# A change to a kernel

A Trainium2 kernel in raw Bass. Each change is traced through the code before it is run; then its result is given, and at the end why.

## The inputs

From the reference program:

~~~python
D_MODEL = 2048
BATCH = 1
SEQ = 256
DEPTH = 2
D_MIX = D_MODEL
RET_HEADS = 4
RET_DIM = D_MIX // 4
RET_HEAD_DIM = RET_DIM // RET_HEADS
RET_CHUNK = 128
ROPE_BASE = 10000.0
HG_HEADS = 4
HG_DIM = D_MIX // 4
HG_HEAD_DIM = HG_DIM // HG_HEADS
HG_CHUNK = 64
M_DIM = D_MIX - RET_DIM - HG_DIM
M_HEAD_DIM = 64
M_HEADS = M_DIM // M_HEAD_DIM
M_GROUPS = 2
M_STATE = 128
M_CONV = 4
M_CHUNK = 128
M_CONV_DIM = M_DIM + 2 * M_GROUPS * M_STATE
D_FF = 4 * D_MODEL
DEEPNORM_ALPHA = (2 * DEPTH) ** 0.25
DEEPNORM_BETA = (8 * DEPTH) ** -0.25
LN_EPS = 1e-5
RMS_EPS = 1e-6
N_ADA = 6
IN_SPLITS = (RET_DIM, RET_DIM, RET_DIM, RET_DIM,
             HG_DIM, HG_DIM, HG_DIM, HG_DIM,
             M_DIM, M_CONV_DIM, M_HEADS)
IN_COLS = 4 * RET_DIM + 4 * HG_DIM + M_DIM + M_CONV_DIM + M_HEADS
kernel_name = "hymba_style_ret_hgrn2_ssd_deepnorm_adaln"
_drawn_inputs = setup_inputs
def setup_inputs(seed: int = 0) -> dict:
    key = jax.random.key(seed)
    ks = jax.random.split(key, 20)
    f32 = jnp.float32
    nrm = lambda k, shp, s: jax.random.normal(k, shp, f32) * s
    dt0 = jnp.exp(jax.random.uniform(ks[12], (DEPTH, M_HEADS), f32, math.log(1e-3), math.log(1e-1)))
    return {
        "x": nrm(ks[0], (BATCH, SEQ, D_MODEL), 1.0),
        "c": nrm(ks[1], (BATCH, D_MODEL), 1.0),
        "positions": jnp.tile(jnp.arange(SEQ, dtype=jnp.int32)[None], (BATCH, 1)),
        "lb_logits": nrm(ks[2], (DEPTH, HG_DIM), 0.1),
        "w_in": nrm(ks[3], (DEPTH, D_MODEL, IN_COLS), D_MODEL ** -0.5),
        "w_out": nrm(ks[4], (DEPTH, D_MIX, D_MODEL), D_MIX ** -0.5 * DEEPNORM_BETA),
        "w_ada": nrm(ks[5], (DEPTH, D_MODEL, N_ADA * D_MODEL), 0.3 * D_MODEL ** -0.5),
        "b_ada": nrm(ks[6], (DEPTH, N_ADA * D_MODEL), 0.02),
        "ln_g": 1.0 + nrm(ks[7], (DEPTH, 2, D_MODEL), 0.02),
        "ln_b": nrm(ks[8], (DEPTH, 2, D_MODEL), 0.02),
        "hg_norm_w": 1.0 + nrm(ks[9], (DEPTH, HG_DIM), 0.02),
        "m_conv_w": nrm(ks[10], (DEPTH, M_CONV, M_CONV_DIM), M_CONV ** -0.5),
        "m_conv_b": nrm(ks[11], (DEPTH, M_CONV_DIM), 0.02),
        "m_dt_bias": dt0 + jnp.log(-jnp.expm1(-dt0)),
        "m_a_log": jnp.log(jax.random.uniform(ks[13], (DEPTH, M_HEADS), f32, 1.0, 16.0)),
        "m_d": 1.0 + nrm(ks[14], (DEPTH, M_HEADS), 0.02),
        "m_norm_w": 1.0 + nrm(ks[15], (DEPTH, M_DIM), 0.02),
        "w1": nrm(ks[16], (DEPTH, D_MODEL, D_FF), D_MODEL ** -0.5),
        "w2": nrm(ks[17], (DEPTH, D_FF, D_MODEL), D_FF ** -0.5 * DEEPNORM_BETA),
    }
def setup_inputs(seed=0):
    import zlib
    import numpy as np
    out = dict(_drawn_inputs(seed))
    spreads = {}
    factors = {'lb_logits': 5.962, 'hg_norm_w': 8.0, 'm_conv_b': 5.687, 'm_d': 8.0, 'm_norm_w': 7.327}
    for name, (base, spread) in spreads.items():
        noise = np.random.default_rng([zlib.crc32(name.encode()), seed]).standard_normal(out[name].shape)
        drawn = base * np.exp(spread * noise) if base else spread * noise
        out[name] = __import__('jax').numpy.asarray(drawn.astype(out[name].dtype))
    for name, factor in factors.items():
        out[name] = (out[name] * factor).astype(out[name].dtype)
    return out
~~~

## The kernel

This version passes the check below. Parts that the changes do not touch are left out, as marked.

~~~python
import math
from contextlib import ExitStack
import numpy as np
import concourse.bass as bass
from concourse import mybir
ALU = mybir.AluOpType
ACT = mybir.ActivationFunctionType
AX = mybir.AxisListType
F32 = mybir.dt.float32
F32R = mybir.dt.float32r
BF16 = mybir.dt.bfloat16
I32 = mybir.dt.int32
ds = bass.ds
P = 128
D = 2048
SEQ = 256
DEPTH = 2
KT = D // P
DFF = 4 * D
IN_COLS = 6672
# ... lines 21 to 26 stand in the diff
NUNIT = NPASS * KT
FF0 = 9
TAIL, LAST_TAIL = 4, 6
H_AT = {0: 0, 1: 1, 2: 2, 4: 3, 6: 4, 8: 5, 10: 6, 12: 7}
RES_AT = {4: (0, 0), 5: (0, 1), 7: (1, 0), 8: (1, 1), 10: (2, 0), 11: (2, 1), 14: (3, 0), 15: (3, 1)}
BY_POOL = [[], []]
GROUPS = 4
ALPHA = (2 * DEPTH) ** 0.25
# ... lines 35 to 41 stand in the diff
ADA_AT = [{}, {}]
ADA_DUE = [{due: q for q, _, due in plan} for plan in ADA_PLAN]
for plan, at_ in zip(ADA_PLAN, ADA_AT):
# ... lines 45 to 47 left out
COL0 = [2048, 3072, 5120, 6144, 0, 1024, 4096]
OUT_ORDER = [4, 5, 6, 7, 0, 1, 2, 3] + list(range(8, 16))
# ... lines 50 to 54 left out
K_ID, K_TRI, K_DG = 0, 128, 128 + 384
# ... lines 56 to 59 left out
T_C, T_HGW, T_CB, T_MNW, T_CW, T_LB, T_LNG, T_LNB = 192, 208, 216, 240, 256, 352, 360, 408
# ... lines 61 to 84 left out
def hybrid_trunk(nc, x, c, positions, lb_logits, w_in, w_out, w_ada, b_ada, ln_g, ln_b, hg_norm_w,
                 m_conv_w, m_conv_b, m_dt_bias, m_a_log, m_d, m_norm_w, w1, w2, consts, out):
    with ExitStack() as ctx:
        place = {"at": (nc.sbuf_base + 63) // 64 * 64}
        def sb(name, shape, dt=F32, at=None):
            size = int(np.prod(shape[1:])) * (2 if dt == BF16 else 4)
            if at is None:
                at = place["at"]
                place["at"] += (size + 31) // 32 * 32
            t = nc.alloc_sbuf_tensor_at(name, shape, dt, offset=at)
            return t
        base = place["at"]
        X = sb("X", [P, 2, D])
# ... lines 98 to 102 left out
        t2l_at = place["at"]
        T2l = sb("T2l", [P, KT, SEQ], F32R)
        raw_at = place["at"]
        RAW = sb("RAW", [P, RAW_SLOTS, UW])
# ... lines 107 to 109 left out
        ACC = sb("ACC", [P, UW])
        K = sb("K", [P, K_KEEP])
# ... lines 112 to 115 left out
        PT = sb("PT", [P, 456])
        ADA = sb("ADA", [P, DEPTH * 96])
        CT = sb("CT", [P, KT])
# ... lines 119 to 123 left out
        SC = sb("SC", [P, 2, KT])
        SH = sb("SH", [P, 2, KT])
# ... lines 126 to 143 left out
        DTC = sb("DTC", [P, 2, 2, 16])
# ... lines 145 to 151 left out
        KB = 1024
        def W(name, kb, shape, dt=F32):
            return sb(name, shape, dt, at=w_at + kb * KB)
# ... lines 155 to 197 left out
        LNG = W("LNG", 8, [P, D])
        GB = W("GB", 16, [P, D])
# ... lines 200 to 210 stand in the diff
        ANG = W("ANG", 16, [P, 2, 64])
# ... lines 212 to 217 left out
        PS = ctx.enter_context(nc.psum_tensor("PS", [P, 8, 512], F32))
        PB = [PS[:, i, :] for i in range(8)]
        class Signal:
            def __init__(self, name, per=0, first=0):
                self.sem = ctx.enter_context(nc.semaphore(name))
# ... lines 223 to 229 stand in the diff
        lo_pool = Signal("lo_pool", len(BY_POOL[0]))
# ... lines 231 to 237 stand in the diff
        tail = Signal("tail", 6)
# ... lines 239 to 244 left out
        hT_tx = Signal("hT_tx", 32)
        hT_ready = Signal("hT_ready", 32)
        cols_set = Signal("cols_set", 2)
# ... lines 248 to 321 left out
        pro_in = Signal("pro_in")
        pro_x = Signal("pro_x")
        pro_T = Signal("pro_T")
        pro_pt = Signal("pro_pt")
        pro_act = Signal("pro_act")
        pro_c = Signal("pro_c")
# ... lines 328 to 333 stand in the diff
        class Order:
# ... lines 335 to 340 left out
        w_in_r = w_in.rearrange("l k n -> (l k) n")
        w_out_r = w_out.rearrange("l k n -> (l k) n")
        w_ada_r = w_ada.rearrange("l k n -> (l k) n")
# ... lines 344 to 350 left out
        ones = K[:, K_TRI + P:K_TRI + P + 1]
        ones_all = K[:, K_TRI + P:K_TRI + 2 * P]
        HG_X, HG_X1, HG_S, HG_M = [2, 5, 8, 11], [3, 6, 9, 12], [6, 9, 12, 15], [7, 10, 13, 15]
# ... lines 354 to 366 left out
        def work(p, b):
            return PB[4 * (1 - p % 2) + b]
        def split_unit(g, m):
            return m < 2 * KT and (g > 0 or m >= KT)
        def ff_pass(g, m):
            if split_unit(g, m):
                return 10 + m // 8
            return FF0 if m < KT else 12 + m // KT
# ... lines 375 to 377 left out
            return q % 12 // 2 in (2, 5)
# ... lines 379 to 395 stand in the diff
            before = sum(u <= n for u in BY_POOL[layer])
# ... lines 397 to 411 left out
        def _(sp):
            def ada_load(a):
                q, k = divmod(a, 16)
                if a >= 64 + ADR_SLOTS:
                    sp.wait_ge(ada_mac.sem, ada_added(a - ADR_SLOTS))
                row, col = ADA_SEQ[q] // 12 * D + k * P, ADA_SEQ[q] % 12 * UW
                sp.dma_start(ADR[:, adr_slot(a), :], w_ada_r[row:row + P, col:col + UW]
                             ).then_inc(ada_in[adr_slot(a)].sem, 16)
# ... lines 420 to 426 stand in the diff
                    dst = RAW[:, slot, :].rearrange("p (t n) -> p t n", t=2)
                else:
                    dst = RAW[:, slot, 0:src.shape[1]]
# ... lines 430 to 443 stand in the diff
                            src = w_out_r[ds(layer * D + OUT_ORDER[kt] * P, P), (p - 7) * UW:(p - 6) * UW]
                        raw_load(layer, n, src)
                        for a in ADA_AT[layer].get(n - ADA_LAG, ()):
                            ada_load(a)
                for g in range(GROUPS):
                    for m in range(4 * KT):
                        s, kt = divmod(m, KT)
                        n = FF0 * KT + g * 64 + m
                        if split_unit(g, m):
                            src = w1_r[ds(layer * D + m % 8 * 2 * P, 2 * P), ds(g * D + m // 8 * 512, 512)
                                       ].rearrange("(t p) n -> p t n", p=P)
                        elif s < 2:
                            src = w1_r[ds(layer * D + kt * P, P), ds(g * D + s * UW, UW)]
                        else:
                            src = w2_r[ds(layer * DFF + g * D + kt * P, P), (s - 2) * UW:(s - 1) * UW]
# ... lines 459 to 461 left out
            for i in range(8):
                r, ch = divmod(i, 4)
                sp.wait_ge(x_out.sem, i + 1)
                cols = slice(ch * 512, (ch + 1) * 512)
                sp.dma_start(out_r[:, r, cols], X[:, r, cols]).then_inc(out_done.sem, 16)
            sp.wait_ge(out_done.sem, 16 * 8)
        @block.gpsimd
        def _(pool):
            link = Order(pool, order["pool"])
            pool.memset(EPS[:, :], LN_EPS)
            pool.memset(RV[:, :], 1.0)
            pool.memset(RR[:, :], 1.0).then_inc(unit_done.sem, W_SLOTS)
            pool.memset(IDLE[:, :], 0.0)
            pool.memset(SSQ[:, :], 1.0).then_inc(ada_mac.sem, 2)
# ... lines 476 to 482 stand in the diff
            def add_y(layer, k, half):
                for b in range(4):
                    r, col = b // 2, half * UW + (b % 2) * 512
                    pool.wait_ge(gated.sem, gated.at(layer, k + b + 1))
                    xc = X[:, r, col:col + 512]
                    pool.tensor_tensor(xc, xc, Y4[:, b, :], ALU.add).then_inc(x_add.sem, 1)
# ... lines 489 to 546 left out
        def _(act):
# ... lines 548 to 565 left out
            for dst, src in ((CS[:, :], c.rearrange("b (t p) -> (b t) p", p=P)), (K[:, 0:P], consts[:, 0:P])):
                act.dma_start(dst, src).then_inc(pro_c.sem, 16)
            for dst, src in first:
                act.dma_start(dst, src).then_inc(pro_st.sem, 16)
            act.wait_ge(pro_cT.sem, 1)
            act.activation(E16[:, :], PB[0][:, 0:KT], ACT.Exp, scale=-1.0).then_inc(pro_act.sem, 1)
            for dst, src in loads:
                act.dma_start(dst, src, allow_slow_non_contiguous=True).then_inc(pro_in.sem, 16)
            act.wait_ge(pro_T.sem, 1)
            act.activation(PT[:, :], PB[1][:, 0:456], ACT.Copy).then_inc(pro_pt.sem, 1)
            act.wait_ge(pro_in.sem, 16 * 6)
# ... lines 577 to 582 left out
            def hi_split(layer, n):
                w, k = unit_width(n), raw_slot(layer, n)
                act.wait_ge(raw_in[k].sem, raw_landed(layer, n))
                act.wait_ge(unit_done.sem, unit_done.at(layer, n + 1) - W_SLOTS)
                act.activation(WH[:, wh_slot(layer, n), 0:w], RAW[:, k, 0:w], ACT.Copy).then_inc(hi_done.sem, 1)
            def t_out(tt_, src, k, dst, hi_sig, scale, bias):
                for j in range(2):
                    s = scale[:, j:j + 1] if scale is not None else 1.0
                    b = bias[:, j:j + 1] if bias is not None else 0.0
                    cols = src[:, j * SEQ:(j + 1) * SEQ]
# ... lines 593 to 599 stand in the diff
                for j in range(2):
                    if b or j:
                        act.wait_ge(xT.sem, xT.at(layer, 8 * s + b + 1))
                    kt = 2 * b + j
                    cols = x_bank(layer, s, kt)[:, j * SEQ:(j + 1) * SEQ]
                    bias, scale = SH[:, s, kt:kt + 1], SC[:, s, kt:kt + 1]
                    act.activation(HTh[:, kt, :], cols, ACT.Identity, bias=bias, scale=scale).then_inc(hT_hi.sem, 1)
                    if kt >= 4:
                        act.wait_ge(hT_ready.sem, hT_ready.at(layer, 16 * s + kt - 3))
                    act.activation(TX[:, kt % 4, :], cols, ACT.Identity, bias=bias, scale=scale
                                   ).then_inc(hT_tx.sem, 1)
# ... lines 611 to 618 left out
            def rsqrt(layer, k, cols):
                act.wait_ge(rs_in.sem, rs_in.at(layer, k))
                act.activation(RA[:, 0:cols], RV[:, 0:cols], ACT.Sqrt).then_inc(rs_act.sem, 1)
            def ln_sqrt(count, r0, r1):
                act.wait_ge(rs_in.sem, count)
                act.activation(RA[:, r0:r1], MV[:, r0:r1, 1], ACT.Sqrt, bias=EPS[:, 0:1]).then_inc(rs_act.sem, 1)
# ... lines 625 to 679 left out
            def hg_out(layer, i, p):
                h, t = divmod(i, 2)
                act.wait_ge(hg_o.sem, hg_o.at(layer, i + 1))
                o = work(p, 2)[:, 0:P]
                act.activation(LF[:, t, h * P:(h + 1) * P], o, ACT.Copy)
# ... lines 685 to 711 stand in the diff
                            act.wait_ge(hg_f.sem, hg_f.at(layer, 4))
# ... lines 713 to 726 left out
                        if (p, kt - 1) in HG_O:
                            hg_out(layer, HG_O.index((p, kt - 1)), p)
                        if p in (2, 3) and kt in HG_M and HG_M.index(kt) % 2:
                            i = (p - 2) * 4 + HG_M.index(kt)
                            act.wait_ge(hg_s.sem, hg_s.at(layer, i + 1))
                            if i > 1:
# ... lines 733 to 738 stand in the diff
                            act.activation(U[:, :, :], CV[:, :, :], ACT.Silu).then_inc(cv_act.sem, 1)
# ... lines 740 to 765 left out
                        if p == 5 and kt in M_ARG:
# ... lines 767 to 772 left out
                            for e in range(2):
                                hd = 2 * i + e
                                cb = work(5, 2 + i % 2)[:, e * SEQ:(e + 1) * SEQ]
                                act.activation(MW[:, i % 2, e, 0:SEQ], cb, ACT.Relu, scale=-1.0,
                                               bias=DTC[:, 0, 1, hd:hd + 1])
                                ins = act.activation(MW[:, i % 2, e, SEQ:384], cb[:, P:SEQ], ACT.Relu, scale=-1.0,
                                                     bias=DTC[:, 1, 1, hd:hd + 1])
# ... lines 780 to 842 left out
        def _(dve):
# ... lines 844 to 856 left out
            def ada_out(sum_count, col, bank_ap):
                dve.wait_ge(ada_sum.sem, sum_count)
                tt(ADA[:, ds(col, 8)], bank_ap[:, 0:8], PT[:, ds(col, 8)], ALU.add).then_inc(ada_cols.sem, 1)
# ... lines 860 to 867 left out
            def conditioning_out(q, p, b):
                if is_gate(q):
                    gate_out(q, p)
                elif q in turned:
# ... lines 872 to 876 left out
                    tt(ADA[:, ds(q * 8, 8)], TOTAL[:, :], PT[:, ds(q * 8, 8)], ALU.add).then_inc(ada_cols.sem, 1)
                else:
                    ada_out(ADA_POS[q] + 1, q * 8, work(p, b))
            def layer_cols(layer):
                dve.tensor_copy(cHGW[:, :], PT[:, ds(layer * 4 + T_HGW, 4)])
                dve.tensor_copy(cCB[:, :], PT[:, ds(layer * 12 + T_CB, 12)])
                dve.tensor_copy(cMNW[:, :], PT[:, ds(layer * 8 + T_MNW, 8)])
                dve.tensor_copy(cCW[:, :, :], PT[:, ds(layer * 48 + T_CW, 48)])
                dve.tensor_copy(cLB[:, :], LBT[:, ds(layer * 4, 4)])
                dve.tensor_copy(cOML[:, :], OML[:, ds(layer * 4, 4)])
                dve.tensor_copy(cMD[:, :], MD[:, ds(layer * 16, 16)])
                dve.tensor_copy(cDTB[:, :], DTB[:, ds(layer, 1)])
                dve.tensor_copy(cNA[:, :], NA[:, ds(layer, 1)])
            def tables():
                dve.wait_ge(pro_in.sem, 16 * 6)
                dve.tensor_copy(IDR[:, :], K[0:16, 0:16])
                link(dve.tensor_copy(POSF[:, :], POSI[:, :]))
                for r in range(2):
                    ins = ts(ANG[:, r, :], FREQ[:, :], POSF[:, r:r + 1], None, ALU.mult)
                dve.wait_ge(pro_pt.sem, 1)
                lb0, lb1 = PT[:, T_LB:T_LB + 4], PT[:, T_LB + 4:T_LB + 8]
                link(tt(LMX[:, :], lb0, lb1, ALU.max))
                tt(LX[:, 0:4], lb0, LMX[:, :], ALU.subtract)
                tt(LX[:, 4:8], lb1, LMX[:, :], ALU.subtract).then_inc(pro_dve.sem, 1)
                link(ts(RND[:, :, :], ANG[:, :, :], 1.0 / TWO_PI, MAGIC, ALU.mult, ALU.add))
                link(ts(RND[:, :, :], RND[:, :, :], MAGIC, None, ALU.subtract))
                for part in (C1, C2, C3):
                    link(stt(ANG[:, :, :], RND[:, :, :], -part, ANG[:, :, :], ALU.mult, ALU.add))
                ts(ANG[:, :, :], ANG[:, :, :], 3.1415925, -3.1415925, ALU.min, ALU.max).then_inc(pro_dve.sem, 1)
            def tables_end():
                dve.wait_ge(pro_act.sem, 5)
                ts(NA[:, :], AL[:, :], -1.0, None, ALU.mult)
                link(tt(LMX[:, :], LX[:, 0:4], LX[:, 4:8], ALU.add))
                link(dve.reciprocal(LMX[:, :], LMX[:, :]))
                dve.memset(LBT[:, 0:4], 0.0)
                link(tt(LBT[:, 4:8], LX[:, 4:8], LMX[:, :], ALU.mult))
                ts(OML[:, :], LBT[:, :], -1.0, 1.0, ALU.mult, ALU.add)
                link(tt(S2[:, :, :], S2[:, :, :], S2[:, :, :], ALU.mult))
                link(ts(COS[:, :, :], S2[:, :, :], -2.0, 1.0, ALU.mult, ALU.add))
            dve.wait_ge(pro_act.sem, 1)
# ... lines 917 to 944 stand in the diff
                tt(WL[:, k, 0:w], RAW[:, k, 0:w], WH[:, wh_slot(layer, n), 0:w].bitcast(F32),
                   ALU.subtract).then_inc(lo_done.sem, 1)
# ... lines 947 to 949 left out
            def h_lo(layer, s, b):
                for kt in (2 * b, 2 * b + 1):
                    t_lo(TX, hT_tx, hT_tx.at(layer, 16 * s + kt + 1), kt, HTh[:, kt, :], HTl[:, kt, :], hT_ready)
# ... lines 953 to 956 left out
            def newton(count, var, eps, rr, ra):
                dve.wait_ge(rs_act.sem, count)
# ... lines 959 to 962 left out
            def rms(layer, k, cols, width_):
                ts(RV[:, 0:cols], SSQ[:, 0:cols], 1.0 / width_, RMS_EPS, ALU.mult, ALU.add).then_inc(rs_in.sem, 1)
                newton(rs_act.at(layer, k), RV[:, 0:cols], 0.0, RR[:, 0:cols], RA[:, 0:cols]).then_inc(rs_out.sem, 1)
# ... lines 966 to 970 left out
            def quarter(layer, s, i, p, k, passes):
# ... lines 972 to 980 left out
                tt(xc, xc, Y4[:, i, :], ALU.add).then_inc(x_add.sem, 1)
# ... lines 982 to 1059 left out
            def residual(layer, s, ch, part):
                cols = slice(ch * 512, (ch + 1) * 512)
# ... lines 1062 to 1070 left out
            def gate_y(layer, p, k, half, passes, gate):
                dve.wait_ge(unit_done.sem, passes)
                dve.wait_ge(ada_cols.sem, cols_at(layer, gate))
# ... lines 1074 to 1078 left out
            def square(layer, g, k, src):
# ... lines 1080 to 1082 left out
                stt(SQ[:, k % 2, :], src, 0.0, FS[:, k % 2, :], ALU.max, ALU.mult).then_inc(ff_sq.sem, 1)
            def square_sum(layer, g, k):
# ... lines 1085 to 1087 left out
                tt(y, y, PS[:, b0:b0 + 2, 0:SEQ], ALU.add).then_inc(ff_sum.sem, 1)
# ... lines 1089 to 1093 left out
                   T2h[:, 2 * k:2 * k + 2, :].bitcast(F32), ALU.subtract).then_inc(ff_ready.sem, 1)
            def sub_layer_cols(layer, s):
# ... lines 1096 to 1109 stand in the diff
                    sh = 3 - tap
                    ins = stt(dst[:, j, sh:SEQ], src[:, j, 0:SEQ - sh], cCW[:, tap, t:t + 1], dst[:, j, sh:SEQ],
                              ALU.mult, ALU.add)
                    if tap:
                        link(ins)
                if last:
                    ins.then_inc(cv_done.sem, 1)
            def hg_mask(layer, i, p):
                dve.wait_ge(hg_s.sem, hg_s.at(layer, i + 1))
                for b in range(2):
                    ins = tt(MS[:, 4 * b:4 * b + 4, :], work(p, 2 + b)[:, :].rearrange("p (l i) -> p l i", i=P),
                             LM[:, b * 512:(b + 1) * 512].rearrange("p (l i) -> p l i", i=P), ALU.mult)
                ins.then_inc(hg_ms.sem, 1)
                dve.wait_ge(hg_ms.sem, hg_ms.at(layer, i + 1))
                if i:
                    dve.wait_ge(hg_o.sem, hg_o.at(layer, i))
# ... lines 1126 to 1148 stand in the diff
                            sub_layer_cols(layer, 1)
# ... lines 1150 to 1156 stand in the diff
                            dve.wait_ge(set_free.sem, set_free.at(layer, 1))
                            for h in range(4):
                                fh = EQ[:, 2 * h:2 * h + 2, :]
                                ts(fh, fh, cOML[:, h:h + 1], cLB[:, h:h + 1], ALU.mult, ALU.add
                                   ).then_inc(hg_f.sem, 1)
                            dve.wait_ge(hg_f.sem, hg_f.at(layer, 4))
                            ts(KTt[:, :, :], EQ[:, :, :], -1.0, 1.0, ALU.mult, ALU.add).then_inc(hg_k.sem, 1)
# ... lines 1164 to 1168 left out
                        if p in (2, 3) and kt in HG_X1:
                            i = (p - 2) * 4 + HG_X1.index(kt)
                            h, t = divmod(i, 2)
                            dve.wait_ge(hg_e.sem, hg_e.at(layer, i + 1))
                            if i >= 2:
# ... lines 1174 to 1181 stand in the diff
                            j = CONV.index(at)
# ... lines 1183 to 1190 left out
                        if at == (4, 5):
                            dve.wait_ge(dt_exp.sem, dt_exp.at(layer, 1))
                            ts(DTW[2][:, :], DTW[1][:, :], 1.0, None, ALU.add).then_inc(dt_u.sem, 1)
# ... lines 1194 to 1202 left out
                        if at == (4, 7):
# ... lines 1204 to 1210 left out
                            dve.tensor_tensor_scan(CUM[:, :], bc(ones[0:16, :], [16, SEQ]), DTW[0][:, :], 0.0,
                                                   ALU.mult, ALU.add).then_inc(dt_cum.sem, 1)
# ... lines 1213 to 1348 left out
        def _(pe):
            mm, tr = pe.matmul, pe.transpose
            def ada_sums(mac_count, bank_ap):
                pe.wait_ge(ada_mac.sem, mac_count)
                for i in range(8):
                    ins = mm(bank_ap[:, i:i + 1], ACC[:, i * P:(i + 1) * P], ones, start=True, stop=True)
                ins.then_inc(ada_sum.sem, 1)
            def gate_sums(mac_count, p):
                pe.wait_ge(ada_mac.sem, mac_count)
                for h in range(2):
                    ins = mm(work(p, 2 + h)[:, :], ones_all, ACC[:, h * 512:(h + 1) * 512], start=True, stop=True)
# ... lines 1360 to 1373 stand in the diff
            for j, rows in enumerate((P, P, 104, 96)):
                at = min(j * P, T_LNG)
# ... lines 1376 to 1385 stand in the diff
                        kt = 2 * b + j
                        ins = tr(x_bank(layer, s, kt)[:, j * SEQ + r * P:j * SEQ + (r + 1) * P],
                                 X[:, r, kt * P:(kt + 1) * P], ident)
# ... lines 1389 to 1411 stand in the diff
                for i, (a, w) in enumerate(((HTh, WH), (HTh, WL), (HTl, WH))):
                    if i == 0:
                        pe.wait_ge(hT_hi.sem, hT_hi.at(layer, 16 * s + kt + 1))
                    if i == 2:
                        pe.wait_ge(hT_ready.sem, hT_ready.at(layer, 16 * s + kt + 1))
                    for j in range(8):
                        dst = bank(p, j // 2)[:, (j % 2) * SEQ:(j % 2 + 1) * SEQ]
                        ins = mm(dst, w[:, slot[w is WL], j * P:(j + 1) * P], a[:, kt, :],
                                 start=first and i == 0 and j % 2 == 0, stop=last and i == 2, skip_group_check=True)
                ins.then_inc(unit_done.sem, 1)
# ... lines 1422 to 1436 left out
            def unit(layer, n, m, p, kt, left, kind, first, last):
# ... lines 1438 to 1447 left out
                else:
                    tiles = 4 if kind == "bc" else 8
                    for j in range(tiles):
                        dst = bank(p, j // 2)[:, (j % 2) * SEQ:(j % 2 + 1) * SEQ]
# ... lines 1452 to 1503 left out
            def hg_output(layer, i, p):
                h, t = divmod(i, 2)
                cols = slice(h * P, (h + 1) * P)
# ... lines 1507 to 1509 left out
                if t == 1:
                    pe.wait_ge(hg_sx.sem, hg_sx.at(layer, (i + 1) // 2))
                    ins = mm(o, SX[:, :], V[:, 0, cols], start=False, stop=True)
                ins.then_inc(hg_o.sem, 1)
            def rows_to_t2(src, bank_of, n):
                for j in range(n):
                    for r in range(2):
# ... lines 1517 to 1522 stand in the diff
                    if p == 1:
                        pe.wait_ge(hT_tx.sem, hT_tx.at(layer, 16))
# ... lines 1525 to 1541 left out
                    for kt in range(KT):
                        n = p * KT + kt
# ... lines 1544 to 1550 stand in the diff
                            for h in range(4):
                                for t in range(2):
# ... lines 1553 to 1579 left out
                        if at == (4, 11):
                            pe.wait_ge(xs_rows.sem, xs_rows.at(layer, 2))
                            pe.wait_ge(dt_cum.sem, dt_cum.at(layer, 1))
                            for r in range(2):
                                for w, src in enumerate((DTT, CUM)):
                                    c0 = (2 * r + w) * 16
# ... lines 1586 to 1756 left out
~~~

## The check

Each version is built for the chip and then run in the instruction-level simulator with its race detector on. The run must end, and the outputs must be finite and agree with the reference within bounds. A version can fail by a data race, a semaphore race, a deadlock, NaN or inf, wrong values, a read of memory that it has not written, or a refusal by the build. The simulator fills memory that was never written with NaN and refuses most reads of bytes that still belong to an earlier tile.

## Change 1, to the kernel above

~~~diff
--- before.py
+++ after.py
@@ -21,6 +21,12 @@
 UW = 1024
 RAW_SLOTS, W_SLOTS, ADR_SLOTS = 9, 6, 3
 PRO_SLOTS = 16
+PRO_ROUNDS = 3
+PRO_UNITS, PRO_SPLITS = 11, 14
+BY_TENSOR = [a for a in range(64) if (a < 48 and a % 16 in (3, 6, 9, 12, 15)) or a in (51, 55, 59, 63)]
+BY_VECTOR = [a for a in range(64) if a not in BY_TENSOR]
+UNITS_AFTER = {39: (0,), 41: (1,), 43: (2,), 45: (3,), 49: (4,), 51: (5,), 53: (6,), 55: (7,), 57: (8,), 59: (9,),
+               61: (10,), 63: (11,)}
 AHEAD = 4
 ADA_LAG = 5
 NPASS = 25
@@ -35,7 +41,7 @@
 LN_EPS, RMS_EPS = 1e-5, 1e-6
 ADA_SEQ = [0, 1, 2, 3, 6, 7, 8, 9, 4, 5, 10, 11, 12, 13, 14, 15, 18, 19, 20, 21, 16, 17, 22, 23]
 ADA_POS = {q: s for s, q in enumerate(ADA_SEQ)}
-ADA_PLAN = [[(6, 0, 18), (7, 19, 34), (8, 35, 50), (9, 75, 92), (4, 93, 106), (5, 107, 134),
+ADA_PLAN = [[(6, 12, 28), (7, 29, 50), (8, 75, 92), (9, 93, 106), (4, 107, 125), (5, 126, 140),
              (10, 144, 172), (11, 173, 195), (12, 196, 220), (13, 221, 248), (14, 249, 266),
              (15, 267, 292), (18, 293, 315), (19, 316, 340), (20, 341, 364), (21, 365, 392)],
             [(16, 80, 106), (17, 107, 134), (22, 144, 172), (23, 173, 195)]]
@@ -200,11 +206,11 @@
         LNB = W("LNB", 24, [P, D])
         Y4 = W("Y4", 0, [P, 4, 512])
         FS, SQ = Y4[:, 0:2, :], Y4[:, 2:4, :]
-        PACC = [[ACC, W("ACC2", 24, [P, UW])], [W("ACC3", 28, [P, UW]), W("ACC4", 4, [P, UW])]]
+        PACC = [ACC, W("ACC2", 24, [P, UW])]
         RAW2 = sb("RAW2", [P, PRO_SLOTS - RAW_SLOTS, UW], at=t2h_at)
         ST = W("ST", 0, [P, 4, P])
         CS = W("CS", 3, [KT, P])
-        LMs = W("LMs", 8, [P, 1024])
+        LMs = sb("LMs", [P, 1024], at=t2l_at + 12 * KB)
         FREQ = W("FREQ", 12, [P, 64])
         POSI = sb("POSI", [P, 2], I32, at=w_at + 13 * KB)
         POSF = W("POSF", 14, [P, 2])
@@ -223,7 +229,7 @@
                 self.per, self.first = per, first
             def at(self, layer, count):
                 return self.first + layer * self.per + count
-        raw_in = [Signal(f"raw_in{i}", 0, 16 * 64 // PRO_SLOTS) for i in range(RAW_SLOTS)]
+        raw_in = [Signal(f"raw_in{i}", 0, 16 * PRO_ROUNDS) for i in range(RAW_SLOTS)]
         raw2_in = [Signal(f"raw2_in{i}") for i in range(PRO_SLOTS - RAW_SLOTS)]
         hi_done = Signal("hi_done", NUNIT)
         lo_done = Signal("lo_done", NUNIT - len(BY_POOL[0]))
@@ -231,7 +237,7 @@
         unit_done = Signal("unit_done", NUNIT, W_SLOTS)
         set_free = Signal("set_free", 7)
         ada_in = [Signal(f"ada_in{i}") for i in range(ADR_SLOTS)]
-        ada_mac = Signal("ada_mac", 192, 64 + 2)
+        ada_mac = Signal("ada_mac")
         ada_sum = Signal("ada_sum", 12, 4)
         ada_cols = Signal("ada_cols", 12, 4)
         ada_total = Signal("ada_total")
@@ -328,6 +334,8 @@
         pro_cT = Signal("pro_cT")
         pro_k = Signal("pro_k")
         pro_lm = Signal("pro_lm")
+        pro_pe = Signal("pro_pe")
+        pro_cols = Signal("pro_cols")
         pro_dve = Signal("pro_dve")
         out_done = Signal("out_done")
         order = {e: Signal(f"{e}_order") for e in ("act", "dve", "pool")}
@@ -379,17 +387,34 @@
         def cols_at(layer, q):
             return ADA_POS[12 * layer + q] + 1
         def x_bank(layer, s, kt):
-            return work(s * FF0, 3 if kt == 1 and (layer or s) else kt // 2 % 4)
+            if layer == 0 and s == 0:
+                return work(0, kt // 2 % 3)
+            return work(s * FF0, 3 if kt == 1 else kt // 2 % 4)
         def adr_slot(a):
             return (a - 64) % ADR_SLOTS
         def ada_arrived(a):
             return ada_in[adr_slot(a)].sem, 16 * ((a - 64) // ADR_SLOTS + 1)
         def ada_added(a):
-            return a + 1 + 2
+            return 2 + len(BY_VECTOR) + a - 64 + 1
         def pro_slot(a):
-            i = a % PRO_SLOTS
-            return (RAW[:, i, :], raw_in[i].sem) if i < RAW_SLOTS else (RAW2[:, i - RAW_SLOTS, :],
-                                                                        raw2_in[i - RAW_SLOTS].sem)
+            if a >= PRO_ROUNDS * PRO_SLOTS:
+                i = (a - PRO_ROUNDS * PRO_SLOTS) % (PRO_SLOTS - RAW_SLOTS)
+                rounds = PRO_ROUNDS + (a - PRO_ROUNDS * PRO_SLOTS) // (PRO_SLOTS - RAW_SLOTS) + 1
+                return RAW2[:, i, :], raw2_in[i].sem, 16 * rounds
+            i, rounds = a % PRO_SLOTS, a // PRO_SLOTS + 1
+            if i < RAW_SLOTS:
+                return RAW[:, i, :], raw_in[i].sem, 16 * rounds
+            return RAW2[:, i - RAW_SLOTS, :], raw2_in[i - RAW_SLOTS].sem, 16 * rounds
+        def pro_used(a):
+            if a in BY_TENSOR:
+                return pro_pe.sem, BY_TENSOR.index(a) + 1
+            return ada_mac.sem, 2 + BY_VECTOR.index(a) + 1
+        def pro_before(a):
+            if a >= PRO_ROUNDS * PRO_SLOTS:
+                return a - (PRO_SLOTS - RAW_SLOTS)
+            return a - PRO_SLOTS
+        def pro_bank(g):
+            return (PB[3], PB[2], PB[7], PB[7])[g]
         def by_pool(layer, n):
             return n in BY_POOL[layer]
         def lo_ready(layer, n):
@@ -420,7 +445,7 @@
             def raw_load(layer, n, src):
                 slot = raw_slot(layer, n)
                 if layer == 0 and n < RAW_SLOTS:
-                    sp.wait_ge(ada_mac.sem, 2 + 64 - PRO_SLOTS + n + 1)
+                    sp.wait_ge(*pro_used((PRO_ROUNDS - 1) * PRO_SLOTS + n))
                 else:
                     sp.wait_ge(unit_done.sem, unit_done.at(layer, n + 1) - RAW_SLOTS)
                 if len(src.shape) == 3:
@@ -430,14 +455,23 @@
                 sp.dma_start(dst, src).then_inc(raw_in[slot].sem, 16)
             for a in range(64):
                 if a >= PRO_SLOTS:
-                    sp.wait_ge(ada_mac.sem, a - PRO_SLOTS + 3)
-                dst, arrived = pro_slot(a)
-                sp.dma_start(dst, w_ada_r[(a % 16) * P:(a % 16 + 1) * P, (a // 16) * UW:(a // 16 + 1) * UW]
-                             ).then_inc(arrived, 16)
+                    sp.wait_ge(*pro_used(pro_before(a)))
+                dst, arrived, _ = pro_slot(a)
+                src = w_ada_r[(a % 16) * P:(a % 16 + 1) * P, 0:2 * D]
+                if a < 32:
+                    src = src[:, a // 16 * D:a // 16 * D + UW]
+                else:
+                    dst = dst.rearrange("p (t n) -> p t n", t=2)
+                    src = src.rearrange("p (t n) -> p t n", t=2)[:, :, UW + (a // 16 - 2) * 512:UW + (a // 16 - 1) * 512]
+                sp.dma_start(dst, src).then_inc(arrived, 16)
+                for n in UNITS_AFTER.get(a, ()):
+                    raw_load(0, n, w_in_r[n * P:(n + 1) * P, COL0[0]:COL0[0] + UW])
             for layer in range(DEPTH):
                 for p in range(FF0):
                     for kt in range(KT):
                         n = p * KT + kt
+                        if layer == 0 and n <= UNITS_AFTER[63][-1]:
+                            continue
                         if p < 7:
                             src = w_in_r[ds(layer * D + kt * P, P), COL0[p]:COL0[p] + width(p)]
                         else:
@@ -476,7 +510,7 @@
             pool.dma_start(X[:, :, :], x_r).then_inc(pro_x.sem, 16)
             pool.wait_ge(pro_x.sem, 16)
             pool.memset(NMR[:, :], 0.0).then_inc(x_ready.sem, 6)
-            pool.wait_ge(ada_mac.sem, 64 + 2)
+            pool.wait_ge(hi_done.sem, hi_done.at(0, 16))
             for dst, src in ((LMs[:, :], consts[:, K_LM:K_LM + 1024]), (MLR[:, :], consts[:, K_ML:K_LM]),
                              (K[:, K_DG:], consts[:, K_DG:K_KEEP])):
                 pool.dma_start(dst, src).then_inc(pro_k.sem, 16)
@@ -593,7 +627,9 @@
                     act.activation(tt_[:, (k + j) % 4, :], cols, ACT.Identity, bias=b, scale=s)
                     act.activation(dst[:, j, :], cols, ACT.Identity, bias=b, scale=s).then_inc(hi_sig.sem, 1)
             def h_tiles(layer, s, b):
-                if b == 0:
+                if layer == 0 and s == 0 and b in (0, 4):
+                    act.wait_ge(pro_cols.sem, 1 + b // 4)
+                elif b == (6 if layer == 0 and s == 0 else 0):
                     act.wait_ge(cols_set.sem, cols_set.at(layer, s + 1))
                 if b == 0:
                     act.wait_ge(xT_first.sem, xT_first.at(layer, s + 1))
@@ -685,27 +721,29 @@
                 act.activation(HJ[:, :], o, ACT.Square, accum_out=SSQ[:, t * 4 + h:t * 4 + h + 1]
                                ).then_inc(hg_oe.sem, 1)
             act.activation(ACT_IDLE[:, :], PT[:, 0:1], ACT.Identity)
-            for n in range(2):
+            for b in range(4):
+                h_tiles(0, 0, b)
+            for n in range(PRO_SPLITS):
                 hi_split(0, n)
-            h_tiles(0, 0, 0)
-            for n in range(2, W_SLOTS):
-                hi_split(0, n)
+                if n in (6, 7):
+                    h_tiles(0, 0, n - 2)
+            h_tiles(0, 0, 6)
             for layer in range(DEPTH):
                 for p in range(FF0):
                     for kt in range(KT):
                         n = p * KT + kt
-                        if W_SLOTS <= n + AHEAD < FF0 * KT + 2:
+                        if (W_SLOTS if layer else PRO_SPLITS) <= n + AHEAD < FF0 * KT + 2:
                             hi_split(layer, n + AHEAD)
                         at = (p, kt)
-                        if p == 0 and kt % 2 == 0 and kt < 14:
+                        if layer and p == 0 and kt % 2 == 0 and kt < 14:
                             h_tiles(layer, 0, kt // 2 + 1)
+                        if layer == 0 and at == (0, 10):
+                            h_tiles(0, 0, 7)
                         if at == (1, 3) and layer == 0:
                             for r in range(2):
                                 act.activation(X[:, r, :], X[:, r, :], ACT.Copy, scale=ALPHA)
                         if at == (8, 6):
                             scale_ln(layer, 0)
-                        if at == (1, 1) and layer == 0:
-                            act.wait_ge(pro_lm.sem, 1)
                         if kt == 1 and 1 <= p <= 7:
                             evacuate(layer, p - 1)
                         if at == (1, 4):
@@ -733,6 +771,8 @@
                                 act.wait_ge(hg_o.sem, hg_o.at(layer, i - 1))
                             act.activation(SX[:, :], work(p, 0)[:, 0:P], ACT.Copy).then_inc(hg_sx.sem, 1)
                         if at == (3, 3):
+                            if layer == 0:
+                                act.wait_ge(pro_lm.sem, 1)
                             conv_tap3(layer, 2, U, CV, 0, 8)
                         if at == (4, 4):
                             act.wait_ge(cv_done.sem, cv_done.at(layer, 1))
@@ -917,28 +957,6 @@
             link(ts(E16[:, :], E16[:, :], 1.0, None, ALU.add))
             link(dve.reciprocal(E16[:, :], E16[:, :]))
             link(tt(CT[:, :], E16[:, :], PB[0][:, 0:KT], ALU.mult))
-            for a in range(64):
-                if a == 32:
-                    tables()
-                if a == 16:
-                    dve.wait_ge(pro_pt.sem, 1)
-                if a == 40:
-                    tables_end()
-                    layer_cols(0)
-                block_, arrived = pro_slot(a)
-                chains = 2 if a < 48 else 1
-                acc, k = PACC[a // 16 % 2][a % chains], a % 16
-                dve.wait_ge(arrived, 16 * (a // PRO_SLOTS + 1))
-                if k < chains:
-                    if a >= 32:
-                        dve.wait_ge(ada_sum.sem, a // 16 - 1)
-                    ins = ts(acc[:, :], block_, CT[:, k:k + 1], None, ALU.mult)
-                else:
-                    dve.wait_ge(ada_mac.sem, a + 3 - chains)
-                    ins = stt(acc[:, :], block_, CT[:, k:k + 1], acc[:, :], ALU.mult, ALU.add)
-                ins.then_inc(ada_mac.sem, 1)
-                if a >= 16 and a % 16 == 8:
-                    ada_out(a // 16, (a // 16 - 1) * 8, PB[3])
             def lo_split(layer, n):
                 w, k = unit_width(n), raw_slot(layer, n)
                 dve.wait_ge(hi_done.sem, hi_done.at(layer, n + 1))
@@ -1096,14 +1114,10 @@
                 a0, li = layer * 96 + 48 * s, 2 * layer + s - 1
                 dve.wait_ge(ada_cols.sem, cols_at(layer, 3 + 6 * s))
                 sc, sh, shift = SC[:, s, :], SH[:, s, :], ADA[:, ds(a0, 16)]
-                if li < 0:
-                    ts(sc, ADA[:, ds(a0 + 16, 16)], 1.0, None, ALU.add)
-                    dve.tensor_copy(sh, shift).then_inc(cols_set.sem, 1)
-                else:
-                    link(ts(sc, ADA[:, ds(a0 + 16, 16)], 1.0, None, ALU.add))
-                    link(tt(sh, sc, PT[:, T_LNB + 16 * li:T_LNB + 16 * li + 16], ALU.mult))
-                    tt(sh, sh, shift, ALU.add)
-                    tt(sc, sc, PT[:, T_LNG + 16 * li:T_LNG + 16 * li + 16], ALU.mult).then_inc(cols_set.sem, 1)
+                link(ts(sc, ADA[:, ds(a0 + 16, 16)], 1.0, None, ALU.add))
+                link(tt(sh, sc, PT[:, T_LNB + 16 * li:T_LNB + 16 * li + 16], ALU.mult))
+                tt(sh, sh, shift, ALU.add)
+                tt(sc, sc, PT[:, T_LNG + 16 * li:T_LNG + 16 * li + 16], ALU.mult).then_inc(cols_set.sem, 1)
             def conv(layer, src, dst, j, t, last):
                 dve.wait_ge(cv_in.sem, cv_in.at(layer, t + 1))
                 for tap in (2, 1, 0):
@@ -1126,23 +1140,92 @@
                 link(tt(MS[:, 0:4, :], MS[:, 0:4, :], MS[:, 4:8, :], ALU.add))
                 link(tt(MS[:, 0:2, :], MS[:, 0:2, :], MS[:, 2:4, :], ALU.add))
                 tt(SM[:, :], MS[:, 0, :], MS[:, 1, :], ALU.add).then_inc(hg_sm.sem, 1)
+            def first_mul(a):
+                block_, arrived, count = pro_slot(a)
+                acc, k = PACC[a // 16 % 2], a % 16
+                dve.wait_ge(arrived, count)
+                if k == 0:
+                    if a >= 32:
+                        dve.wait_ge(ada_sum.sem, a // 16 - 1)
+                    ins = ts(acc[:, :], block_, CT[:, 0:1], None, ALU.mult)
+                else:
+                    dve.wait_ge(ada_mac.sem, 2 + BY_VECTOR.index(a))
+                    ins = stt(acc[:, :], block_, CT[:, k:k + 1], acc[:, :], ALU.mult, ALU.add)
+                ins.then_inc(ada_mac.sem, 1)
+            def first_muls(blocks):
+                for a in blocks:
+                    if a in BY_VECTOR:
+                        first_mul(a)
+            def first_out(g):
+                if g < 2:
+                    ada_out(g + 1, 16 * g, pro_bank(g))
+                    return
+                dve.wait_ge(ada_sum.sem, g + 1)
+                c0 = 8 + 4 * (g - 2)
+                both = slice(c0, c0 + 32)
+                out, bias = (x[:, both].rearrange("p (t n) -> p t n", t=2)[:, :, 0:4] for x in (ADA, PT))
+                tt(out, pro_bank(g)[:, 0:8].rearrange("p (t n) -> p t n", t=2), bias, ALU.add).then_inc(ada_cols.sem, 1)
+            def first_cols(g, t0, t1):
+                dve.wait_ge(ada_cols.sem, g + 1)
+                ts(SC[:, 0, t0:t1], ADA[:, 16 + t0:16 + t1], 1.0, None, ALU.add)
+                dve.tensor_copy(SH[:, 0, t0:t1], ADA[:, t0:t1]).then_inc((cols_set if g == 3 else pro_cols).sem, 1)
+            first_muls(range(0, 16))
+            dve.wait_ge(pro_pt.sem, 1)
+            tables()
+            first_muls(range(16, 24))
+            first_out(0)
+            tables_end()
+            layer_cols(0)
+            first_muls(range(24, 36))
+            first_out(1)
+            first_cols(1, 0, 8)
+            first_muls(range(36, 39))
+            h_lo(0, 0, 0)
+            first_muls(range(39, 40))
+            h_lo(0, 0, 1)
+            first_muls(range(40, 42))
             lo_split(0, 0)
-            ada_out(4, 24, PB[3])
-            sub_layer_cols(0, 0)
-            for n in range(1, 4):
+            h_lo(0, 0, 2)
+            first_muls(range(42, 43))
+            lo_split(0, 1)
+            h_lo(0, 0, 3)
+            first_muls(range(43, 45))
+            lo_split(0, 2)
+            first_muls(range(45, 46))
+            lo_split(0, 3)
+            first_muls(range(46, 50))
+            lo_split(0, 4)
+            first_out(2)
+            first_cols(2, 8, 12)
+            first_muls(range(50, 52))
+            lo_split(0, 5)
+            first_muls(range(52, 54))
+            lo_split(0, 6)
+            h_lo(0, 0, 4)
+            first_muls(range(54, 56))
+            lo_split(0, 7)
+            h_lo(0, 0, 5)
+            for n in range(8, 12):
+                first_muls(range(40 + 2 * n, 42 + 2 * n))
                 lo_split(0, n)
-            h_lo(0, 0, 0)
-            for n in range(4, W_SLOTS):
-                lo_split(0, n)
+            lo_split(0, 12)
+            first_out(3)
+            first_cols(3, 12, 16)
+            lo_split(0, 13)
+            h_lo(0, 0, 6)
             for layer in range(DEPTH):
                 for p in range(FF0):
                     for kt in range(KT):
                         n = p * KT + kt
                         at = (p, kt)
-                        if (layer or n + AHEAD >= W_SLOTS) and n + AHEAD < FF0 * KT + 2:
+                        if p in (2, 3) and kt in HG_M:
+                            hg_mask(layer, (p - 2) * 4 + HG_M.index(kt), p)
+                        if (layer or n + AHEAD >= PRO_SPLITS) and n + AHEAD < FF0 * KT + 2:
                             lo_split(layer, n + AHEAD)
-                        if p == 0 and kt % 2 == 0 and kt < 14:
+                        if layer and p == 0 and kt % 2 == 0 and kt < 14:
                             h_lo(layer, 0, kt // 2 + 1)
+                        if layer == 0 and at == (0, 10):
+                            h_lo(0, 0, 7)
                         if layer and p == 0 and kt in RES_AT:
                             residual(layer, 0, *RES_AT[kt])
                         if at == (8, 11):
@@ -1150,7 +1233,7 @@
                         if n - 2 in ADA_DUE[layer]:
                             q = ADA_DUE[layer][n - 2]
                             conditioning_out(q, p, ada_bank(n - 2))
-                        if at == (0, 12) and layer == 0:
+                        if at == (1, 9) and layer == 0:
                             dve.wait_ge(pro_k.sem, 16 * 3)
                             dve.tensor_copy(LM[:, :], LMs[:, :]).then_inc(pro_lm.sem, 1)
                         if at == (1, 3):
@@ -1174,8 +1257,6 @@
                                 dve.wait_ge(hg_s.sem, hg_s.at(layer, i - 1))
                             tt(EQ2[:, i % 2], E2[:, i % 2], bc(QT[:, h, t * P:(t + 1) * P].unsqueeze(1), [P, 8, P]),
                                ALU.mult).then_inc(hg_eq.sem, 1)
-                        if p in (2, 3) and kt in HG_M:
-                            hg_mask(layer, (p - 2) * 4 + HG_M.index(kt), p)
                         for a in ADA_AT[layer].get(n, ()):
                             ada_mul(a)
                         if at in CONV:
@@ -1360,14 +1441,14 @@
                 ins.then_inc(ada_sum.sem, 1)
             def conditioning_sums(q, p, b):
                 if is_gate(q):
-                    gate_sums(16 * (ADA_POS[q] + 1) + 2, p)
+                    gate_sums(ada_added(16 * ADA_POS[q] + 15), p)
                 elif q in turned:
-                    pe.wait_ge(ada_mac.sem, 16 * (ADA_POS[q] + 1) + 2)
+                    pe.wait_ge(ada_mac.sem, ada_added(16 * ADA_POS[q] + 15))
                     for i in range(8):
                         ins = tr(work(p, 2 + i // 4)[:, i % 4 * P:(i % 4 + 1) * P], ACC[:, i * P:(i + 1) * P], ident)
                     ins.then_inc(ada_sum.sem, 1)
                 else:
-                    ada_sums(16 * (ADA_POS[q] + 1) + 2, work(p, b))
+                    ada_sums(ada_added(16 * ADA_POS[q] + 15), work(p, b))
             pe.wait_ge(pro_c.sem, 16 * 2)
             tr(PB[0][:, 0:KT], CS[:, :], ident[0:KT, 0:KT]).then_inc(pro_cT.sem, 1)
             pe.wait_ge(pro_st.sem, 16 * 10)
@@ -1376,10 +1457,11 @@
                 ins = tr(PB[1][:, at:at + rows], ST[0:rows, j, :], ident[0:rows, 0:rows])
             ins.then_inc(pro_T.sem, 1)
             def x_transpose(layer, s, b):
-                if b >= 4:
-                    pe.wait_ge(hT_tx.sem, hT_tx.at(layer, 16 * s + 2 * (b - 4) + 2))
-                if b == 3 and (layer or s):
-                    pe.wait_ge(hT_tx.sem, hT_tx.at(layer, 16 * s + 2))
+                if layer == 0 and s == 0:
+                    if b >= 3:
+                        pe.wait_ge(hT_tx.sem, hT_tx.at(0, 2 * (b - 3) + 2))
+                elif b >= 3:
+                    pe.wait_ge(hT_tx.sem, hT_tx.at(layer, 16 * s + 2 * max(b - 4, 0) + 2))
                 pe.wait_ge(x_ready.sem, x_ready.at(layer, 6 * s + (2 if b == 0 else 4 if b < 4 else 6)) - 6)
                 for j in range(2):
                     for r in range(2):
@@ -1389,23 +1471,6 @@
                     if b == 0 and j == 0:
                         ins.then_inc(xT_first.sem, 1)
                 ins.then_inc(xT.sem, 1)
-            for q in range(4):
-                if q:
-                    pe.wait_ge(ada_cols.sem, q)
-                else:
-                    pe.wait_ge(pro_in.sem, 16 * 6)
-                if q == 3:
-                    pe.wait_ge(ada_mac.sem, 60 + 2)
-                    for b in range(4):
-                        x_transpose(0, 0, b)
-                pe.wait_ge(ada_mac.sem, 16 * (q + 1) + 2)
-                for i in range(8):
-                    cols = slice(i * P, (i + 1) * P)
-                    even, odd = PACC[q % 2]
-                    ins = mm(PB[3][:, i:i + 1], even[:, cols], ones, start=True, stop=q == 3)
-                    if q < 3:
-                        ins = mm(PB[3][:, i:i + 1], odd[:, cols], ones, start=False, stop=True)
-                ins.then_inc(ada_sum.sem, 1)
             def first_unit(layer, s, n, p, kt, first, last):
                 pe.wait_ge(*lo_ready(layer, n))
                 slot = (wh_slot(layer, n), raw_slot(layer, n))
@@ -1517,6 +1582,63 @@
                         ins = tr(bank_of(j // 2)[:, (j % 2) * SEQ + r * P:(j % 2) * SEQ + (r + 1) * P],
                                  src[:, r, j * P:(j + 1) * P], ident)
                 ins.then_inc(t2_T.sem, 1)
+            def first_block(a):
+                g, k = divmod(a, 16)
+                block_, arrived, count = pro_slot(a)
+                pe.wait_ge(arrived, count)
+                for i in range(8):
+                    ins = mm(pro_bank(g)[:, i:i + 1], block_[:, i * P:(i + 1) * P], CT[:, k:k + 1],
+                             start=a % 16 == 3 and i == 0, stop=False, skip_group_check=True)
+                ins.then_inc(pro_pe.sem, 1)
+            def first_sums(g):
+                pe.wait_ge(*pro_used(BY_VECTOR[-1] if g == 3 else 16 * g + 14))
+                for i in range(8):
+                    ins = mm(pro_bank(g)[:, i:i + 1], PACC[g % 2][:, i * P:(i + 1) * P], ones, start=False,
+                             stop=True, skip_group_check=True)
+                ins.then_inc(ada_sum.sem, 1)
+            def early_unit(n):
+                first_unit(0, 0, n, 0, n, n == 0, False)
+            pe.wait_ge(pro_in.sem, 16 * 6)
+            pe.wait_ge(*pro_used(BY_VECTOR[0]))
+            for a in (3, 6, 9):
+                first_block(a)
+            for b in range(3):
+                x_transpose(0, 0, b)
+            first_block(12)
+            first_block(15)
+            first_sums(0)
+            for a in (19, 22, 25, 28, 31):
+                first_block(a)
+            first_sums(1)
+            first_block(35)
+            first_block(38)
+            pe.wait_ge(ada_cols.sem, 2)
+            x_transpose(0, 0, 3)
+            early_unit(0)
+            first_block(41)
+            x_transpose(0, 0, 4)
+            early_unit(1)
+            first_block(44)
+            x_transpose(0, 0, 5)
+            early_unit(2)
+            x_transpose(0, 0, 6)
+            early_unit(3)
+            first_block(47)
+            first_sums(2)
+            early_unit(4)
+            pe.wait_ge(ada_cols.sem, 3)
+            first_block(51)
+            early_unit(5)
+            early_unit(6)
+            first_block(55)
+            early_unit(7)
+            x_transpose(0, 0, 7)
+            early_unit(8)
+            first_block(59)
+            early_unit(9)
+            early_unit(10)
+            first_block(63)
+            first_sums(3)
             for layer in range(DEPTH):
                 for p in range(FF0):
                     kind = "bc" if p == 3 else "cols" if p in (0, 2) else "rows"
@@ -1544,7 +1666,9 @@
                         at = (p, kt)
                         if n - 3 in ADA_DUE[layer]:
                             pe.wait_ge(ada_cols.sem, ADA_POS[ADA_DUE[layer][n - 3]] + 1)
-                        if p == 0 and kt in H_AT and (layer or H_AT[kt] >= 4):
+                        if layer == 0 and n < PRO_UNITS:
+                            continue
+                        if layer and p == 0 and kt in H_AT:
                             x_transpose(layer, 0, H_AT[kt])
                         if at == (1, 8):
                             pe.wait_ge(hg_lnf.sem, hg_lnf.at(layer, 1))
~~~

### Trace

1. The diff, hunk by hunk.
   - Constants: `PRO_ROUNDS`, `BY_TENSOR`, `BY_VECTOR`, `UNITS_AFTER`; `ADA_PLAN` gets new starts and dues.
   - `PACC` shrinks to two buffers; `LMs` moves to `t2l_at + 12 KB`.
   - Bases of `raw_in` and `ada_mac` change; `pro_pe` and `pro_cols` are new.
   - `x_bank` uses three banks at layer 0, s=0; `pro_slot`, `pro_used`, `pro_before`, `pro_bank` are rewritten or new.
   - SP: re-sliced `w_ada` loads, with units 0..11 loaded inside them.
   - Pool: the mask loads wait on `hi_done` 16.
   - ACT: tiles 0..7 first, 14 early splits, `pro_lm` wait moved to (3,3).
   - DVE: new prologue, partial SC/SH columns, `hg_mask` earlier, LM copy at (1,9).
   - PE: adaLN blocks as matmuls, eleven early units.

2. Counts. `BY_TENSOR` holds 15 blocks below 48 plus 51, 55, 59, 63, so 19; `BY_VECTOR` holds 45. `ada_mac` ends the prologue at 2+45=47. `ada_added(64)`=48, and q=6 at position 4 waits for `ada_added(79)`=63=47+16. Block 4 waits for 2+3=5, after blocks 0, 1, 2. The counts agree.

3. Slots. Blocks 0..47 make three rounds of 16, so each `raw_in` ends at 48, its new base. Block 48 uses RAW2[0], whose previous user is 48-7=41 (41%16=9, RAW2[0]), at count 16·4. Block 54 follows 47 in RAW2[6]; block 55 follows 48 at 16·5; block 62 follows 55. Unit n<9 reuses RAW[n] after `pro_used(32+n)`: unit 3 waits on PE block 35, unit 6 on PE block 38, the others on vector adds. Unit 9 waits for `unit_done` 7, which is unit 0 done. Every overwrite has its reader's wait.

4. Are the output columns right? Group 2 takes source columns 1024..1535 and 3072..3583, so its eight 128-column pieces belong at ADA 8..11 and 24..27. `both` = 8..40 with n=16 and `[0:4]` names exactly these. Group 3 gives 12..15 and 28..31. Groups 0 and 1 go to ADA 0 and 16. `first_cols` reads ADA[t] as shift and ADA[16+t] as scale: 0..8, 8..12, 12..16, each after `ada_cols` 2, 3, 4.

5. PSUM accumulation. `start` is set only at a%16==3 and i==0. The Trainium skill's PSUM page says that this clears the bits of the whole bank, so columns 1..7 overwrite on their first matmul and later blocks add. The first tensor blocks 3, 19, 35, 51 all satisfy the test. The `PACC` product with `ones` then adds with start=False. Both operands are fp32 SBUF, legal for PE.

6. Bank reuse. Groups sit in PB[3], PB[2], PB[7], PB[7]. Unit 0 writes PB[0..3] after `ada_cols` 2, so both readouts are over, and the CT and PT reads precede them. Group 3 opens PB[7] after `ada_cols` 3. Pass 1 reaches PB[7] only after unit 12, whose `hT_hi` 13 follows `cols_set`, hence `first_out(3)`.

7. x banks PB[4..6]. kt 0 and 1 now share PB[4] while `xT_first` fires between them. Could ACT read PB[4] while PE writes kt 1? `h_tiles(0,0,0)` also waits for `pro_cols` 1, behind `first_out(1)` and `ada_sum` 2, and PE issues `first_sums(1)` after transposes 0..2. The TensorE page has matmuls complete in program order, so no overlap. Transpose 3 waits for `hT_tx` 2, 4 for 4, 6 for 8, 7 for 10: each the last reader of its bank.

8. Deadlock hunt, start.
   - ACT kt 4..7 need `hT_ready` 1..4, from `h_lo` 0 and 1, which need only tiles 0..3.
   - DVE `lo_split(0)` needs `hi_split(0)`, behind `h_tiles` 3; that needs transpose 3, behind PE block 38 and `ada_cols` 2. All earlier.
   - Load 48 needs PE block 41, after unit 0, after `lo_split(0)`.
   - DVE add 48 comes after `lo_split(3)`: no cycle.

9. Middle and end.
   - `first_out(2)` needs unit 3 and block 47; DVE has split 0..4.
   - `h_lo(4)` needs `h_tiles(4)`, after `hi_split(6)` (unit 0) and `pro_cols` 2, already given.
   - Add 58 needs load 58, after PE block 51, after `ada_cols` 3.
   - Add 62 needs block 55, after unit 6.
   - `first_out(3)` needs unit 10, which needs `lo_split(10)` and `h_lo(5)`, both issued.
   - `hi_split(13)` needs unit 7. `h_tiles(6)` needs `hT_ready` 10.
   - At n=10 both engines resume with split 14, then tile pair 7. PE resumes at 11, and unit 12's tiles are in DVE's queue. No cycle.

10. `PACC` reuse: block 32 waits for `ada_sum` 1, block 48 for 2. SP skips its loop body for n≤11, `ada_load` included; that loses keys up to 6, and the plan now begins at 12, loaded at n=17. None is lost.

11. `LMs`. RAW2 is 28 KB from `t2h_at`; T2h is followed by T2l, each apparently 16 KB, so RAW2 ends at T2l+12 KB where `LMs` begins. The Pool wait, `hi_done` 16, comes after `h_tiles` 6 and so after `first_sums(3)`, covering old accumulator readers too. The release at (3,3) comes before the CV write. Buffers placed between are in left-out lines.

12. `hg_mask` before `lo_split(n+4)`: splits through n+3 are issued already, and `hg_s` at kt 6, 9, 12, 15 precedes or equals mask kt 7, 10, 13, 15. `hg_o(i-1)` belongs to an earlier item; its position in `HG_O` is left out. No cycle shows.

13. New dues. 28 is (1,12). Gate 4 at 125 is (7,13): sums in `work(7,2..3)`=PB[2..3], readout at n=127, still p=7, and PE waits at n=128 before pass 8 writes PB[0..3]. Gate 5 at 140 reads out at (8,14). Whether the left-out T2 transposes still use PB[2..3] at (7,13) is not printed; `gate_sums` itself waits only on `ada_mac`.

14. Weighing. Counts, slots, columns, banks and the interleaving all close. The riskiest new access is ACT's early read of the shared bank PB[4], closed by the `pro_cols` wait behind `ada_sum` 2. What remains is unseen placement of `LMs` neighbours and the p=7 bank at due 125; a fault there would be a race. The forecast is a pass.

Verdict before the run: it passes the check (chance of passing: 74 in 100).

### Result

The version passed the check. It also gave the right result on a Trainium2 chip.

## Why change 1 passed

A near version failed with a data race:

~~~text
RaceCondition: Single-core race (core 0)
READ(CT_66) without proper synchronization with prior op WRITE(CT_66) which is DVE instruction #3, but this READ is only synchronized with DVE instructions through #0.
Prior Instruction I-6273 : DVE TensorTensor wait:S[dve_order]>=2 out=[dt.float32@CT_66_set:[[16, 128], [1, 16]]] in=[dt.float32@E16_157_set:[[16, 128], [1, 16]], dt.float32@PS_set:[[4096, 128], [1, 16]]] op=AluOpType.mult  update:S[dve_order]++1
[cut]
~~~

From that version to this one:

~~~diff
--- before.py
+++ after.py
@@ -1600,4 +1600,5 @@
                 first_unit(0, 0, n, 0, n, n == 0, False)
             pe.wait_ge(pro_in.sem, 16 * 6)
+            pe.wait_ge(*pro_used(BY_VECTOR[0]))
             for a in (3, 6, 9):
                 first_block(a)
~~~

The easiest place to break is the first read of `CT` by PE. The change makes `first_block` use `CT[:, k:k + 1]` as a matmul operand; the old PE prologue multiplied accumulators by `ones`.

`CT` is the result of DVE's `link(tt(CT[:, :], E16[:, :], PB[0][:, 0:KT], ALU.mult))`. `first_block(3)` waits for its block's DMA, and before it PE waits for `pro_in` and `pro_st`. These count DMAs and say nothing of that DVE multiply.

The line that closes it is `pe.wait_ge(*pro_used(BY_VECTOR[0]))`. `BY_VECTOR[0]` is 0, so it asks for `ada_mac` 2+0+1 = 3: two from Pool's memset and one from DVE's first product, which itself reads `CT` after the linked write.

The near version lacks only this line. Its message names the pair in part: the prior write is I-6273, the DVE TensorTensor into `CT_66`, DVE instruction #3, while the read is synchronized only through #0. The reader is not named; it is likely `first_block(3)`. The deciding rule is in the code and message, and the Trainium skill's overview page agrees: engines run in parallel and meet only through semaphores.

The trace in hindsight. The forecast was right, but no step decided the real risk: who orders DVE's write of `CT` before PE's new read. Step 5 checked the operands' legality and the start flags of these matmuls, not that order, and step 14 named `PB[4]` as riskiest. The ordering argument of step 7 for `PB[4]` recounts correctly, but its word "now" is false: the old `x_bank` also gave kt 0 and kt 1 `work(0, 0)` at layer 0, s=0, so the sharing is not new. What is new is that ACT's read waits on `pro_cols` instead of `cols_set`.

Steps 11, 12 and 13 rested on left-out lines: what is placed around `LMs`, the place of `hg_o` in `HG_O`, and the use of PB[2..3] at (7,13). The passing simulator run reported no fault at any of them; the chip gave the right result, which shows correct values there but not the absence of every race.

To carry over. When work moves to another engine, list every operand it now reads, small shared columns included, and find the wait on that engine that follows the producer's write; here the wait on block 3's DMA did not cover `CT`.
